# FFN hidden-sum spill (Strassen-Winograd operand halves to DRAM) and operand prefetch for the output projection

A Trainium2 kernel in Tile, reviewed for correctness before it was run.

## The reference

~~~python
import math
import jax, jax.numpy as jnp
from jax import lax
import numpy as np
D_MODEL = 1024
BATCH = 1
SEQ = 1024
DEPTH = 1
PLE_DIM = 256
D_FF = 2816
EPS = 1e-6
GLA_HEADS = 4
GLA_DK = 128
GLA_DV = 256
GLA_LOWRANK = 16
GLA_TAU = 16.0
GLA_CHUNK = 64
DSA_HEADS = 8
DSA_LATENT = 128
IDX_HEADS = 8
IDX_DIM = 64
TOPK_MAX = 256
Q_BLOCK = 128
REL_BUCKETS = 32
REL_MAX_DIST = 128
IN_SIZES = (
    GLA_HEADS * GLA_DK,
    GLA_HEADS * GLA_DK,
    GLA_HEADS * GLA_DV,
    GLA_HEADS * GLA_DV,
    GLA_LOWRANK,
    DSA_HEADS * DSA_LATENT,
    DSA_LATENT,
    IDX_HEADS * IDX_DIM,
    IDX_DIM,
    IDX_HEADS,
    2 * D_MODEL,
)
D_IN = sum(IN_SIZES)
kernel_name = "gla_dsa_parallel_hybrid_macaron"
def rms_norm(x, g):
    xf = x.astype(jnp.float32)
    y = xf * lax.rsqrt(jnp.mean(xf * xf, axis=-1, keepdims=True) + EPS)
    return (y * g.astype(jnp.float32)).astype(x.dtype)
def swiglu(x, w_in, w_out):
    gate, up = jnp.split(x @ w_in, 2, axis=-1)
    return (jax.nn.silu(gate) * up) @ w_out
def t5_bucket(dist):
    max_exact = REL_BUCKETS // 2
    d = jnp.maximum(dist, 0)
    ratio = jnp.maximum(d, 1).astype(jnp.float32) / max_exact
    large = max_exact + (jnp.log(ratio) / math.log(REL_MAX_DIST / max_exact)
                         * (REL_BUCKETS - max_exact)).astype(jnp.int32)
    large = jnp.minimum(large, REL_BUCKETS - 1)
    return jnp.where(d < max_exact, d, large)
def gla_chunked(q, k, v, log_a):
    B, H, S, dk = q.shape
    dv = v.shape[-1]
    C = GLA_CHUNK
    N = S // C
    def to_chunks(t):
        return jnp.moveaxis(t.reshape(B, H, N, C, t.shape[-1]), 2, 0)
    causal = jnp.tril(jnp.ones((C, C), dtype=bool))[:, :, None]
    def step(state, inp):
        qi, ki, vi, gi = inp
        b = jnp.cumsum(gi.astype(jnp.float32), axis=2)
        o_inter = jnp.einsum('bhtd,bhde->bhte', qi * jnp.exp(b), state)
        diff = b[:, :, :, None, :] - b[:, :, None, :, :]
        decay = jnp.exp(jnp.where(causal, diff, -jnp.inf))
        scores = jnp.einsum('bhtd,bhsd,bhtsd->bhts', qi, ki, decay)
        o_intra = jnp.einsum('bhts,bhse->bhte', scores, vi)
        b_last = b[:, :, -1:, :]
        k_dec = ki * jnp.exp(b_last - b)
        new_state = (jnp.exp(b_last[:, :, 0, :])[..., None] * state
                     + jnp.einsum('bhsd,bhse->bhde', k_dec, vi))
        return new_state, o_inter + o_intra
    state0 = jnp.zeros((B, H, dk, dv), jnp.float32)
    _, out = lax.scan(step, state0, (to_chunks(q), to_chunks(k), to_chunks(v), to_chunks(log_a)))
    return jnp.moveaxis(out, 0, 2).reshape(B, H, S, dv)
def dsa_attention(q, c_kv, q_idx, k_idx, w_idx, rel_bias):
    B, S, H, dc = q.shape
    top_k = min(TOPK_MAX, S // 4)
    nb = S // Q_BLOCK
    key_pos = jnp.arange(S, dtype=jnp.int32)
    bidx = jnp.arange(B)[:, None, None]
    def blocks(t):
        return jnp.moveaxis(t.reshape(B, nb, Q_BLOCK, *t.shape[2:]), 1, 0)
    def one_block(args):
        blk, qb, qib, wb = args
        q_pos = blk * Q_BLOCK + jnp.arange(Q_BLOCK, dtype=jnp.int32)
        dots = jnp.einsum('bthd,bsd->bths', qib, k_idx).astype(jnp.float32) * (IDX_DIM ** -0.5)
        w = wb.astype(jnp.float32) * (IDX_HEADS ** -0.5)
        score = jnp.einsum('bths,bth->bts', jax.nn.relu(dots), w)
        causal = key_pos[None, :] <= q_pos[:, None]
        score = jnp.where(causal[None], score, -jnp.inf)
        _, sel = lax.top_k(score, top_k)
        valid = sel <= q_pos[None, :, None]
        kv_sel = c_kv[bidx, sel]
        bias = rel_bias[t5_bucket(q_pos[None, :, None] - sel)]
        logits = (jnp.einsum('bthc,btkc->bthk', qb, kv_sel).astype(jnp.float32) * (dc ** -0.5)
                  + jnp.moveaxis(bias, -1, 2).astype(jnp.float32))
        logits = jnp.where(valid[:, :, None, :], logits, -jnp.inf)
        probs = jax.nn.softmax(logits, axis=-1)
        return jnp.einsum('bthk,btkc->bthc', probs.astype(kv_sel.dtype), kv_sel)
    out = lax.map(one_block, (jnp.arange(nb, dtype=jnp.int32), blocks(q), blocks(q_idx), blocks(w_idx)))
    return jnp.moveaxis(out, 0, 1).reshape(B, S, H, dc)
def hybrid_mixer(u, w_in, alpha_w, alpha_b, gla_norm_g, gla_w_out, ckv_g, dsa_w_out, rel_bias, w_out):
    B, S, _ = u.shape
    split_pts = np.cumsum(IN_SIZES)[:-1].tolist()
    (gq, gk, gv, gr, ga, dq, dkv, iq, ik, iw, gates) = jnp.split(u @ w_in, split_pts, axis=-1)
    def heads(t, n):
        return t.reshape(B, S, n, -1).transpose(0, 2, 1, 3)
    log_a = jax.nn.log_sigmoid((ga @ alpha_w + alpha_b).astype(jnp.float32)) / GLA_TAU
    o = gla_chunked(heads(gq, GLA_HEADS) * (GLA_DK ** -0.5), heads(gk, GLA_HEADS),
                    heads(gv, GLA_HEADS), heads(log_a, GLA_HEADS))
    o = rms_norm(o, gla_norm_g.reshape(GLA_HEADS, 1, GLA_DV)).astype(u.dtype)
    o = o.transpose(0, 2, 1, 3).reshape(B, S, GLA_HEADS * GLA_DV) * jax.nn.silu(gr)
    y_gla = o @ gla_w_out
    c_kv = rms_norm(dkv, ckv_g)
    od = dsa_attention(dq.reshape(B, S, DSA_HEADS, DSA_LATENT), c_kv,
                       iq.reshape(B, S, IDX_HEADS, IDX_DIM), ik, iw, rel_bias)
    y_dsa = od.reshape(B, S, DSA_HEADS * DSA_LATENT) @ dsa_w_out
    g_gla, g_dsa = jnp.split(jax.nn.sigmoid(gates), 2, axis=-1)
    return (g_gla * y_gla + g_dsa * y_dsa) @ w_out
def setup_inputs(seed: int = 0) -> dict:
    key = jax.random.key(seed)
    ks = jax.random.split(key, 24)
    L, D, F = DEPTH, D_MODEL, D_FF
    def dense(k, shape, fan_in):
        return jax.random.normal(k, shape, jnp.float32) * (fan_in ** -0.5)
    def gain(k, shape):
        return 1.0 + 0.05 * jax.random.normal(k, shape, jnp.float32)
    return {
        "x": jax.random.normal(ks[0], (BATCH, SEQ, D), jnp.float32),
        "p": jax.random.normal(ks[1], (DEPTH, BATCH, SEQ, PLE_DIM), jnp.float32),
        "ffn1_norm": gain(ks[2], (L, D)),
        "ffn1_w_in": dense(ks[3], (L, D, 2 * F), D),
        "ffn1_w_out": dense(ks[4], (L, F, D), F),
        "mix_norm": gain(ks[5], (L, D)),
        "mix_w_in": dense(ks[6], (L, D, D_IN), D),
        "gla_alpha_w": dense(ks[7], (L, GLA_LOWRANK, GLA_HEADS * GLA_DK), GLA_LOWRANK),
        "gla_alpha_b": 0.1 * jax.random.normal(ks[8], (L, GLA_HEADS * GLA_DK), jnp.float32),
        "gla_out_norm": gain(ks[9], (L, GLA_HEADS * GLA_DV)),
        "gla_w_out": dense(ks[10], (L, GLA_HEADS * GLA_DV, D), GLA_HEADS * GLA_DV),
        "ckv_norm": gain(ks[11], (L, DSA_LATENT)),
        "dsa_w_out": dense(ks[12], (L, DSA_HEADS * DSA_LATENT, D), DSA_HEADS * DSA_LATENT),
        "rel_bias": 0.5 * jax.random.normal(ks[13], (REL_BUCKETS, DSA_HEADS), jnp.float32),
        "mix_w_out": dense(ks[14], (L, D, D), D),
        "ffn2_norm": gain(ks[15], (L, D)),
        "ffn2_w_in": dense(ks[16], (L, D, 2 * F), D),
        "ffn2_w_out": dense(ks[17], (L, F, D), F),
        "ple_norm": gain(ks[18], (L, D)),
        "ple_w_gate": dense(ks[19], (L, D, D), D),
        "ple_w_proj": dense(ks[20], (L, PLE_DIM, D), PLE_DIM),
        "final_norm": gain(ks[21], (D,)),
    }
def reference(x, p, ffn1_norm, ffn1_w_in, ffn1_w_out, mix_norm, mix_w_in, gla_alpha_w, gla_alpha_b,
              gla_out_norm, gla_w_out, ckv_norm, dsa_w_out, rel_bias, mix_w_out, ffn2_norm, ffn2_w_in,
              ffn2_w_out, ple_norm, ple_w_gate, ple_w_proj, final_norm):
    h = x
    for i in range(DEPTH):
        h = h + 0.5 * swiglu(rms_norm(h, ffn1_norm[i]), ffn1_w_in[i], ffn1_w_out[i])
        h = h + hybrid_mixer(rms_norm(h, mix_norm[i]), mix_w_in[i], gla_alpha_w[i], gla_alpha_b[i],
                             gla_out_norm[i], gla_w_out[i], ckv_norm[i], dsa_w_out[i], rel_bias,
                             mix_w_out[i])
        h = h + 0.5 * swiglu(rms_norm(h, ffn2_norm[i]), ffn2_w_in[i], ffn2_w_out[i])
        hn = rms_norm(h, ple_norm[i])
        h = h + jax.nn.sigmoid(hn @ ple_w_gate[i]) * (p[i] @ ple_w_proj[i])
    return rms_norm(h, final_norm)
_drawn_inputs = setup_inputs
def setup_inputs(seed=0):
    import zlib
    import numpy as np
    out = dict(_drawn_inputs(seed))
    spreads = {}
    factors = {'gla_alpha_b': 4.714,
     'gla_out_norm': 11.206,
     'ckv_norm': 8.0,
     'ffn2_norm': 3.299,
     'ple_norm': 55.328}
    for name, (base, spread) in spreads.items():
        noise = np.random.default_rng([zlib.crc32(name.encode()), seed]).standard_normal(out[name].shape)
        drawn = base * np.exp(spread * noise) if base else spread * noise
        out[name] = __import__('jax').numpy.asarray(drawn.astype(out[name].dtype))
    for name, factor in factors.items():
        out[name] = (out[name] * factor).astype(out[name].dtype)
    return out
~~~

## The kernel before

This version failed with a data race:

~~~text
RaceCondition: Single-core race (core 0)
READ(ts_758) without proper synchronization with prior op WRITE(h4_255) that updates DMAHW7_49 to 16, but this READ only waited on DMAHW7_49 >= 0. Both are SDMA packets (numbered per (queue, engine) ring, over the whole run, in the order their producers registered them): prior is packets on HWDGE queue of SP (qSPDynamicHW) engines 0,1,2,3,4,5,6,7,8,9,10,11,12,13,14,15 (#7 on engine 0); current is packets on HWDGE queue of SP (qSPDynamicHW) engines 0,1,2,3,4,5,6,7,8,9,10,11,12,13,14,15 (#14 on engine 0): same ring (engine 0), but no packet from #7 up to (not including) #14 carries DMB, and a bi [cut]
Prior Instruction I-256 :  SP DMACopy out=[dt.float32@h4_255_set:[[1024, 128], [1, 1024]]] in=[dt.float32@xT_set+524288:[[1024, 128], [1, 1024]]] queue=qSPDynamicHW mode=Copy oob_is_err=True cce_op=AluOpType.bypass single_packet=False ant_dge_precooked=True  update:S[DMAHW7_49]+=16
Current Instruction I-833 :  SP DMACopy wait:S[DMAHW6_49]>=16 out=[dt.float32@d_ts1_202_set+512:[[1024, 128], [1, 512]]] in=[dt.float32@ts_758_set+512:[[1024, 128], [1, 512]]] queue=qSPDynamicHW mode=Copy oob_is_err=True cce_op=AluOpType.bypass single_packet=False ant_dge_precooked=True  update:S[DMAHW6_49]+=16
~~~

Parts that the change does not touch are left out, as marked.

~~~python
import collections
import math
from contextlib import ExitStack
import numpy as np
import concourse.bass as bass
import concourse.tile as tile
from concourse import mybir
F32 = mybir.dt.float32
FR = mybir.dt.float32r
U8 = mybir.dt.uint8
I32 = mybir.dt.int32
AF = mybir.ActivationFunctionType
ALU = mybir.AluOpType
AX = mybir.AxisListType
NOSYNC = mybir.DependencyInfo(mybir.DependencyClass.NoSync, mybir.DependencyReason.DATA)
PSUM = bass.MemoryType.PSUM
DRAM = bass.MemoryType.DRAM
P = 128
T = 1024
KD = 8
NF = 22
KP = KD // 2
FP = NF // 2
WINDOWS = ((0, 4), (4, 8), (8, 11))
ORDER = (0, 1, 2, 3, 4, 5, 6, 7)
AHEAD = 4
EPS = 1e-6
TOPK_PACE = 7.0
LAT_SHARE = 0.99
H = 4
LEVELS = (1, 2, 4, 8, 16, 32, 64)
AH = 8
SCALE = 128.0 ** -0.5
LOW31 = 2 ** 31 - 1
TINY = 2.0 ** -126
SIGNED = 6
TOPK_ROUND = 5.0
FUTURE = -2.0e38
NEG = -1.0e30
SEVEN = (1, 5, 6, 3, 7, 2, 4)
BLOCKS = ((1, 1), (2, 1), (1, 2), (2, 2)), ((1, 1), (1, 2), (2, 1), (2, 2))
BANK = {1: 0, 6: 0, 7: 0, 4: 0, 5: 1, 3: 1, 2: 2}
G1, GM, G2, GP, GF, GO = (8 * i for i in range(6))
GAB, GCK, NG = 48, 52, 53
MISC, IQ, DKV, GQ, GK, GV, DQ, GR, GT = 0, 1, 5, 6, 10, 14, 22, 30, 38
def F(ap):
    return ap.bitcast(F32)
class Layer:
# ... lines 49 to 52 left out
    def pool(self, name, bufs=1, side=None, space=None):
        kw = {}
        if space is not None:
            kw["space"] = space
        if space is not DRAM:
            kw["reuse_waits"] = "tile"
        if side is not None:
            kw["side"] = side
        cm = self.tc.tile_pool(name=name, bufs=bufs, **kw)
        return cm
    def unit(self, pool, tag, name, dtype=F32, bufs=None, shape=(P, T)):
        kw = {} if bufs is None else {"bufs": bufs}
        return pool.tile(list(shape), dtype, tag=tag, name=name, **kw)
    def banks(self, **tags):
        if self.pe is not None:
            self.pe.close()
        self.pe = ExitStack()
# ... lines 70 to 72 left out
    def psum(self, shape, dtype, tag=None, name=None):
        if tag in self.tags:
            return self.pp.tile(shape, dtype, tag=tag, name=name, bufs=self.tags[tag])
# ... lines 76 to 80 left out
        if i < own:
            return self.pg.tile(shape, dtype, tag=tag, name=name, bufs=own)
        return self.pp.tile(shape, dtype, tag=more, name=name, bufs=self.tags[more])
    def raw(self, src, kt, small=None):
        if small is not None:
            raw = small.tile([P, kt * P], F32, tag="m", name="wr")
        else:
            raw = self.wp.tile([P, kt * P], F32, tag="wr", name="wr", bufs=4)
        self.nc.sync.dma_start(raw, src)
        return raw
    def weight(self, src, kt, small=None, ac=None, eng=None, raw=None):
        nc = self.nc
        if raw is None:
            raw = self.raw(src, kt, small)
        if small is not None:
            wh, wl = (small.tile([P, kt * P], FR, tag="m", name=n) for n in ("wh", "wl"))
        else:
            wh, wl = (self.wp.tile([P, kt * P], FR, tag="w", name=n, bufs=5) for n in ("wh", "wl"))
# ... lines 99 to 101 left out
    def dense(self, src, kt, xs, w=None, halves=(0, 1), te=None, mid=None, order=None):
# ... lines 103 to 105 left out
        for i, k in enumerate(order or range(kt)):
            self.column(te, ps, (wh, wl), k, xs[k], i == 0, i == kt - 1)
            if mid is not None and i == kt - 3:
                next(mid, None)
        return [(slice(h * 512, h * 512 + 512), ps[h]) for h in halves]
    def column(self, te, ps, w, k, x, first, last):
        (wh, wl), (xh, xl) = w, x
        ks = slice(k * P, (k + 1) * P)
        for ww, moving in ((wh, (xh, xl)), (wl, (xh,))):
            for h in ps:
                for v in moving:
                    te.matmul(ps[h], ww[:, ks], v[:, h * 512:h * 512 + 512],
                              start=first and ww is wh and v is xh, stop=last and ww is wl)
    def split(self, src, pool, tag, gain=None, ac=None, eng=None):
        ac, eng = ac or self.nc.scalar, eng or self.nc.vector
        xh = pool.tile([P, T], FR, tag=tag, name="xh")
        xl = pool.tile([P, T], FR, tag=tag, name="xl")
        if gain is None:
            ac.activation(xh, src, AF.Copy)
            eng.tensor_tensor(xl, src, F(xh), op=ALU.subtract)
# ... lines 126 to 133 left out
    def rsteps(self, ss, n, out, te, direct=True, c0=0, c1=8):
        nc = self.nc
        nb = c1 - c0
        r = self.rp.tile([P, 8], F32, tag="r8", name="r8", bufs=2)[:, :nb]
# ... lines 138 to 155 left out
        rt = self.rp.tile([P, P], F32, tag="rt", name="rt", bufs=1)
        nc.vector.tensor_copy(rt[:nb, :], pt[:nb, :P])
        row = self.dr.tile([nb, P], F32, name="d_r")
# ... lines 159 to 166 left out
    def start(self, jobs, between=None):
        self.jobs, self.plain = jobs, sum(j.plain for j in jobs)
        self.loaded, self.ready, self.todo = 0, [], collections.defaultdict(list)
        self.next = (0, 0)
        self.load7(between)
    def load7(self, between=None):
        if self.loaded < len(self.jobs):
            j = self.jobs[self.loaded]
            self.loaded += 1
            for r, row in ((1, (1, 1)), (0, (2, 1))) if between else ((0, (2, 1)), (1, (1, 1))):
                t = self.wp.tile([P, 1024], F32, tag="wr", name="wr", bufs=4)
# ... lines 178 to 183 left out
    def sums7(self, job, step, eng=None):
        if job >= len(self.jobs):
            return
        j = self.jobs[job]
# ... lines 188 to 191 left out
        if p != 7:
            j.w[p] = self.wsp.tile([P, 512], F32, tag="ws", name="ws")[:, :j.n]
        (eng or self.pl).tensor_tensor(j.w[p], x, y, op=op)
    def headrest(self, src, n):
        w = self.wp.tile([P, 2, 512], FR, tag="w", name="w", bufs=5)
# ... lines 197 to 199 left out
    def split7(self):
        job, q = self.next
        if job < len(self.jobs):
            j = self.jobs[job]
            self.ready.append(self.headrest(j.blk[BLOCKS[job][q]] if j.plain else j.w[SEVEN[q]], j.n))
            self.next = (job, q + 1) if q < (3 if j.plain else 6) else (job + 1, 0)
    def seven(self, job):
        j, ps = self.jobs[job], {}
        for q, p in enumerate(SEVEN):
            at = BANK[p]
            new = at not in ps
            if new:
                ps[at] = self.psum([P, 512], F32, tag="d", name="pd")
            w = self.ready.pop(0)
            for i in range(j.n // P):
                x = j.ops[p][i]
                for ww, half in ((0, 0), (0, 1), (1, 0)):
                    self.te.matmul(ps[at], w[:, ww, i * P:(i + 1) * P], x[:, half * 512:half * 512 + 512],
                                   start=new and i == 0 and ww == 0 and half == 0,
                                   stop=(i + 1) * P == j.n and ww == 1, skip_group_check=True)
            j.done(p, ps[at])
            self.split7()
# ... lines 222 to 224 left out
            if step == 3:
                self.load7()
            for f in self.todo.pop((job, q), []):
                f()
            yield q
    def later(self, job, q, f):
        self.todo[job + q // 7, q % 7].append(f)
    def head(self, src, pool, tag, gain=None):
        o = pool.tile([P, T], FR, tag=tag, name="xo")
        if gain is None:
            self.ac.activation(o[:, :512], src, AF.Copy)
        else:
            self.ac.activation(o[:, :512], src, AF.Copy, scale=gain)
        return o
    def rest(self, o, src, gain=None):
        if gain is None:
            self.ve.tensor_tensor(o[:, 512:], src, F(o[:, :512]), op=ALU.subtract)
        else:
            self.ve.scalar_tensor_tensor(o[:, 512:], src, gain, F(o[:, :512]), op0=ALU.mult, op1=ALU.subtract)
    def part(self, src, pool, tag):
        o = self.head(src, pool, tag)
        self.rest(o, src)
        return o
    def ffn(self, x, square, R, rs, gain2, d, keep, pool, hp, xa, follow, beside=None):
        nc = self.nc
        plain = self.plain
        lo, hi = slice(0, 512), slice(512, 1024)
        self.crowded = [NF + w * KP - i for w in range(len(WINDOWS)) for i in (1, 0)]
        place = x.place
        def m(name="m"):
            return pool.tile([P, 512], F32, tag="m", name=name)
        if plain:
            self.split7()
            x.tile(0)
            self.split7()
            x.tile(1)
            self.split7()
            self.split7()
            for j in range(2, KD):
                x.tile(j)
            for j in range(KD):
                square(j, x.hs[j])
                if j == KD - 3:
                    self.split7()
            self.split7()
            self.load7()
            x.sums(5)
            x.scaled()
            x.bare(6)
            self.split7()
            self.split7()
            self.load7()
            for i in range(3):
                self.sums7(plain, i, self.ve)
            x.bare(7)
            x.bare(4)
        ops = [{p: [None] * (k1 - k0) for p in SEVEN} for k0, k1 in WINDOWS]
        H = [None] * KD
        hid, ts, sp = d["hid"], d["ts"], d["sp"]
        def apart(p, j):
            return p in (5, 6) and j < FP - 1
        def source(p, j):
            t, h = {1: (hid[2 * j], lo), 2: (hid[2 * j + 1], lo), 3: (hid[2 * j + 1], hi), 5: (ts[2 * j], lo),
                    4: (ts[2 * j], hi), 6: (ts[2 * j + 1], lo), 7: (ts[2 * j + 1], hi)}[p]
            return t[:, h]
        def dues(wi):
            k0, k1 = WINDOWS[wi]
            split = [not apart(p, j) for p in SEVEN for j in range(k0, k1)]
            n = sum(split)
            return [sum(sum(split[:c + 1]) <= min(n, -(-n * t // 12)) for c in range(len(split))) for t in range(14)]
        def feed(wi):
            k0, k1 = WINDOWS[wi]
            todo = [(p, i) for p in SEVEN for i in range(k1 - k0)]
            n, asked = len(todo), []
            def ask():
                while todo and len(asked) < 6:
                    p, i = todo.pop(0)
                    t = None
                    if not apart(p, k0 + i):
                        t = m("b")
                        nc.sync.dma_start(t, source(p, k0 + i))
                    asked.append((t, p, i))
            ask()
            yield 0
            for c in range(n):
                ask()
                t, p, i = asked.pop(0)
                if t is None:
                    pl, tag = place(p)
                    ops[wi][p][i] = o = pl.tile([P, T], FR, tag=tag, name="xo")
                    nc.sync.dma_start(F(o), sp[2 * (k0 + i) + p - 5])
                else:
                    ops[wi][p][i] = self.part(t, *place(p))
                yield c + 1
        def bring(n):
            for j in (2 * n, 2 * n + 1):
                H[j] = hp.tile([P, T], F32, tag="h", name="hr")
                nc.sync.dma_start(H[j], (keep or self.a["xT"])[j])
        us = {}
        def sums(f, at=0):
            b1, b2 = us.pop(f - 1), us.pop(f)
            def store(p, src):
                if apart(p, f // 2):
                    xh, xl = (pool.tile([P, 512], FR, tag="m", name="m") for _ in range(2))
                    self.ac.activation(xh, src, AF.Copy)
                    self.ve.tensor_tensor(xl, src, F(xh), op=ALU.subtract)
                    for h, t in ((lo, xh), (hi, xl)):
                        nc.sync.dma_start(sp[2 * (f // 2) + p - 5][:, h], F(t))
            ta, tb = (hp.tile([P, T], F32, tag="h", name="ts") for _ in range(2))
            self.later(f + 1, 2, lambda: (
                self.ve.tensor_tensor(ta[:, lo], b1[:, hi], b1[:, lo], op=ALU.subtract),
                self.pl.tensor_tensor(tb[:, hi], b2[:, hi], b1[:, hi], op=ALU.subtract)))
            part = hi if apart(5, f // 2) else slice(0, T)
            self.later(f + 1, 3, lambda: store(5, ta[:, lo]))
            self.later(f + 1, 4, lambda: self.ve.tensor_tensor(tb[:, lo], b2[:, hi], ta[:, lo], op=ALU.subtract))
            self.later(f + 1, 5, lambda: (
                self.pl.tensor_tensor(ta[:, hi], b2[:, lo], tb[:, lo], op=ALU.subtract), store(6, tb[:, lo]),
                nc.sync.dma_start(ts[f - 1][:, part], ta[:, part]), nc.sync.dma_start(ts[f][:, part], tb[:, part])))
        def hidden(f):
            g = pool.tile([P, T], F32, tag="t", name="g")
            if f == 0:
                us[f] = pool.tile([P, T], F32, tag="t", name="u")
            tt = self.ve.tensor_tensor
            def times_r(t, h):
                (self.ve if f in self.crowded else self.pl).tensor_tensor(t, t, R[:, h], op=ALU.mult)
            def final(A):
                u = us[f]
                self.ve.scalar_tensor_tensor(u[:, lo], A, 0.5, g[:, lo], op0=ALU.mult, op1=ALU.mult)
                nc.sync.dma_start(hid[f], u)
                if f % 2:
                    sums(f)
            def done(p, ps):
                if p == 5 and f:
                    us[f] = hp.tile([P, T], F32, tag="h", name="u")
                u = us.get(f)
                if p in (1, 5, 6):
                    t, h = {1: (g, lo), 5: (u, hi), 6: (g, hi)}[p]
                    self.ac.activation(t[:, h], ps, AF.Copy)
                elif p == 7:
                    tt(u[:, hi], u[:, hi], ps, op=ALU.add)
                    self.ac.activation(g[:, hi], g[:, hi], AF.Silu)
                    times_r(g[:, hi], hi)
                elif p == 4:
                    self.ve.scalar_tensor_tensor(u[:, hi], u[:, hi], 0.5, g[:, hi], op0=ALU.mult, op1=ALU.mult)
                    self.ac.activation(g[:, lo], g[:, lo], AF.Silu)
                    times_r(g[:, lo], lo)
                    self.later(f + 1, 1, lambda: final(ps))
                else:
                    h = lo if p == 2 else hi
                    tt(g[:, h], g[:, h], ps, op=ALU.add)
                    tt(g[:, h], g[:, h], R[:, h], op=ALU.mult)
            def first(p, ps):
                if p == 3:
                    held.append(ps)
                    return
                if p == 7:
                    next(rs, None)
                    done(3, held.pop())
                done(p, ps)
            held = []
            return done if f or plain else first
        def added(n, begin):
            def done(p, ps):
                i, h = {1: (0, lo), 5: (1, hi), 6: (0, hi), 3: (0, hi), 7: (1, hi), 2: (0, lo), 4: (1, lo)}[p]
                if begin and p == 1:
                    for x in (2 * n, 2 * n + 1):
                        H[x] = hp.tile([P, T], F32, tag="h", name="hr")
                t = H[2 * n + i][:, h]
                if begin and p in (1, 5, 6, 4):
                    self.ac.activation(t, ps, AF.Copy)
                else:
                    self.ve.tensor_tensor(t, t, ps, op=ALU.add)
            return done
        def late(x, h):
            t = m()
            nc.sync.dma_start(t, (keep or self.a["xT"])[x][:, h])
            self.later(NF + 2, 2 * x + (h is hi), lambda: self.ve.tensor_tensor(H[x][:, h], H[x][:, h], t, op=ALU.add))
        for f in range(plain, NF):
            self.jobs[f].ops = x.xs
        for wi in range(len(WINDOWS)):
            for n in range(KP):
                j = self.jobs[NF + wi * KP + n]
                j.ops, j.done = ops[wi], added(n, wi == 0 and n == 0)
        pps, ws = [], []
        def matmuls(f, kp, i, a, h, first, last):
            w, o, ps = ws[f][a + 1, i + 1], x.alone[2 * kp + i, h], pps[f][a, h]
            ks = slice(kp * P, (kp + 1) * P)
            for ww, v in ((0, 0), (0, 512), (1, 0)):
                self.te.matmul(ps, w[:, ww, ks], o[:, v:v + 512], start=first and ww == 0 and v == 0,
                               stop=last and ww == 1)
        def evacuate(f):
            g = pool.tile([P, T], F32, tag="t", name="g")
            u = us[f] = (pool.tile([P, T], F32, tag="t", name="u") if f + 1 < plain else
                         hp.tile([P, T], F32, tag="h", name="u"))
# ... lines 419 to 426 left out
        if plain:
            pps.append({(a, h): self.psum([P, 512], F32, tag="d", name="pd") for a in range(2) for h in (0, 512)})
            ws.append({b: self.ready.pop(0) for b in BLOCKS[0]})
            for kp in range(KP):
                for a, i in ((a, i) for a in range(2) for i in range(2)) if kp == KP - 1 else \
                        ((a, i) for i in range(2) for a in range(2)):
                    for h in (0, 512):
                        matmuls(0, kp, i, a, h, kp == 0 and i == 0, kp == KP - 1 and i == 1)
            pps.append({})
            ws.append({b: self.ready.pop(0) for b in BLOCKS[1]})
            for a, h in ((0, 0), (0, 512), (1, 0), (1, 512)):
# ... lines 438 to 446 left out
                for kp in range(KP):
                    for i in range(2):
                        matmuls(1, kp, i, a, h, kp == 0 and i == 0, kp == KP - 1 and i == 1)
            for _ in range(3):
                self.split7()
# ... lines 452 to 456 left out
        else:
            end = KD - 1
            self.later(0, 0, lambda: (x.tile(end, (0,)), x.bare(7, (KP - 1,))))
            self.later(0, 1, lambda: (x.heads(7), x.rests(7), x.tile(end, (1,))))
# ... lines 461 to 463 left out
        follow, raws, xn = list(follow), [], None
        for job in range(plain, len(self.jobs)):
            if job < NF:
                self.jobs[job].done = hidden(job)
            out = job - NF
            last = job == len(self.jobs) - 1
            if out + 1 in (0, KP, 2 * KP):
                wi = (out + 1) // KP
# ... lines 472 to 480 left out
            for q in self.seven(job):
                if feeds is not None and out + 1 not in (-1, KP - 1, 2 * KP - 1):
                    turn += 1
                    while made < min(total, due[turn], freed * turn):
                        made = next(feeds)
                    if made == total:
                        feeds = None
                if out + 2 in (0, KP, 2 * KP) and q == 5:
                    feeds = feed((out + 2) // KP)
                    next(feeds)
                if 0 <= out < KP - 1 and q == 2:
                    bring(out + 1)
                if out == 1 and q in (3, 5):
                    for h in (lo, hi):
                        late(q // 4, h)
                if out > 2 * KP and q in (2, 4):
                    j = 2 * (out - 2 * KP - 1) + (q == 4)
                    square(j, H[j])
                    if j < 2:
                        take(j)
                if last:
                    if q < len(follow):
                        raws.append(self.raw(follow[q], KD))
                    if q in (4, 6) and raws:
                        self.first.append(self.weight(None, KD, ac=self.ac, eng=self.ve, raw=raws.pop(0)))
                    take(*{0: (2,), 3: (3, 4), 5: (5,), 6: (6, 7)}.get(q, ()))
                    if q == 2 and beside is not None:
                        beside()
        for j in (KD - 2, KD - 1):
            square(j, H[j])
        return H, xn, Rn, rsn
    def squares(self, tpool):
        ss = self.unit(self.rp, "ss", "ss", bufs=1)
        R = self.unit(self.rp, "R", "R", bufs=1)
# ... lines 515 to 522 left out
    def run(self):
# ... lines 524 to 531 left out
        for nm, n in (("h", 8), ("q", 4), ("k", 4), ("v", 8), ("sgr", 8), ("dq", 8), ("gate", 16),
                      ("og", 16), ("od", 16), ("hid", NF), ("h2", KD)):
            d[nm] = [dr.tile([P, T], F32, name=f"d_{nm}{i}") for i in range(n)]
        d["sp"] = [dr.tile([P, T], F32, name=f"d_sp{i}") for i in range(2 * (FP - 1))]
        d["ts"] = [dr.tile([P, T], F32, name=f"d_ts{i}") for i in range(NF)]
        d["dkv"] = dr.tile([P, T], F32, name="d_dkv")
        d["bias"] = dr.tile([P, AH, 256], F32, name="d_bias")
        d["rel"] = dr.tile([AH, 384], F32, name="d_rel")
# ... lines 540 to 547 left out
        self.gains = cp.tile([P, NG], F32, name="gains")
# ... lines 549 to 559 left out
        self.ident = cp.tile([P, P], F32, name="ident")
        nc.sync.dma_start(self.ident, a["consts"][:, 0:128])
        self.ones = cp.tile([P, P], F32, name="ones")
        nc.vector.memset(self.ones, 1.0)
        self.mhalf = cp.tile([P, 16], F32, name="mhalf")
# ... lines 565 to 626 left out
        for half in range(2):
            cs = slice(half * 512, half * 512 + 512)
            def gate(n):
                return self.dense(a["wpg"][n], KD, xs, halves=(half,))[0][1]
# ... lines 631 to 674 left out
    def weave(self, first, second, share):
        c1 = c2 = 0.0
        while True:
            if c2 * share <= c1 * (1 - share):
                got = next(second, None)
                if got is not None:
                    c2 += got
                    continue
                c2 = math.inf
            got = next(first, None)
            if got is None:
                break
            c1 += got
        for _ in second:
            pass
    def mixer_in(self, xs, R, d, mk, mv):
# ... lines 691 to 693 left out
        cm = mk.tile([P, P], F32, name="cm")
        nc.sync.dma_start(cm, a["consts"][:, 256:384])
        self.m1 = mk.tile([P, 256], F32, name="m1")
# ... lines 697 to 707 left out
        self.misc = misc = mi.tile([P, T], F32, name="misc")
        for hs, pm in first[0]:
            nc.vector.tensor_tensor(misc[:, hs], pm, R[:, hs], op=ALU.mult)
        zero = mv.tile([P, T], F32, tag="ev", name="zero", bufs=2)
        nc.vector.memset(zero, 0.0)
        kst = mx.tile([P, T], FR, name="kst")
        kz0 = mx.tile([P, T], FR, name="kz0")
        kz1 = mx.tile([P, T], FR, name="kz1")
        klo = mx.tile([P, T], FR, tag="rl", name="klo", bufs=2)
        lo, hi = slice(0, 64), slice(64, 128)
        nc.scalar.activation(kst[lo], misc[lo], AF.Copy)
        nc.scalar.activation(kz0[lo], misc[lo], AF.Copy)
# ... lines 720 to 724 left out
        iw = mx.tile([P, 8, 8], F32, name="iw")
        sc = [None, None] + [mk.tile([P, (b + 1) * P], F32, name=f"sc{b}") for b in range(2, 8)]
        self.sc = sc
        def index_query(n):
            q = mv.tile([P, T], F32, tag="ev", name="iq", bufs=2)
            for hs, pq in proj(IQ + n) if n else first[1]:
                nc.vector.tensor_tensor(q[:, hs], pq, R[:, hs], op=ALU.mult)
            qh = [mx.tile([P, T], FR, tag="qh", name="qh", bufs=4) for _ in range(2)]
            ql = mx.tile([P, T], FR, tag="ql", name="ql", bufs=2)
# ... lines 734 to 740 left out
        def index_score(n, qh, ql):
            for b in range(2, 8):
                nk = (b + 1) * P
                bs = slice(b * P, (b + 1) * P)
                for i in range(2):
                    h = 2 * n + i
# ... lines 747 to 754 left out
                    r = mx.tile([P, T], F32, tag="rl", name="relu", bufs=2)
# ... lines 756 to 773 left out
        dkv = mv.tile([P, T], F32, tag="ev", name="dkv", bufs=2)
# ... lines 775 to 779 left out
        rounds = self.topk(sc, cm, mv)
        todo = []
        for h in range(H):
            todo += [(GQ + h, d["q"][h], "q"), (GK + h, d["k"][h], None)]
            todo += [(GV + i, d["v"][i], None) for i in (2 * h, 2 * h + 1)]
            todo += [(GR + i, d["sgr"][i], AF.Silu) for i in (2 * h, 2 * h + 1)]
        todo += [(DQ + i, d["dq"][i], None) for i in range(8)]
        gp = eg.enter_context(self.pool("gl"))
        gla = self.gla(d, gp)
        spent = 0.0
        for t, _ in enumerate(self.project(todo, xs, R, mv)):
            while spent < TOPK_PACE * (t + 1):
                got = next(rounds, None)
                if got is None:
                    break
                spent += got
            if t < 24 and t % 6 == 5:
                while next(gla):
                    pass
        for _ in rounds:
            pass
        eg.close()
    def topk(self, sc, cm, mv):
# ... lines 803 to 805 left out
        def small(name, dtype=F32):
            return mv.tile([P, 6], dtype, name=f"k_{name}")
# ... lines 808 to 810 left out
        junk = [mv.tile([P, T], U8, name=f"k_junk{i}") for i in range(2)]
# ... lines 812 to 819 left out
        def count(bit, signed):
            blocks = by_sign if signed else range(2, SIGNED)
            c = slice(blocks[0] - 2, blocks[-1] - 1)
            if bit < 31:
                ve.tensor_scalar(cand[:, c], key[:, c], 1 << bit, None, op0=ALU.bitwise_or)
                ve.tensor_tensor(ti[:, c], cand[:, c], flip[:, c], op=ALU.bitwise_xor)
            for b in blocks:
                x, n = slice(b - 2, b - 1), (b + 1) * P
                if signed:
                    nc.scalar.activation(junk[1][:, :n], sc[b], AF.Sign, bias=t[:, x], accum_out=s[:, x])
# ... lines 830 to 832 left out
        def update(bit, signed):
            c = slice(SIGNED - 2, 6) if signed else slice(0, SIGNED - 2)
            ve.tensor_tensor(t[:, c], s[:, c], thr[:, c], op=ALU.is_ge)
            ve.tensor_scalar(inc[:, c], t[:, c], -2.0 ** 31 if bit == 31 else 2.0 ** bit, None, op0=ALU.mult)
# ... lines 837 to 843 left out
        for bit in range(31, -1, -1):
# ... lines 845 to 849 left out
            yield TOPK_ROUND
        c = slice(SIGNED - 2, 6)
        nc.vector.tensor_scalar(flip[:, c], flip[:, c], -2 ** 31, None, op0=ALU.bitwise_xor)
        junk = junk[0]
# ... lines 854 to 871 left out
        for b in bl:
            n, c = (b + 1) * P, slice(b - 2, b - 1)
            nc.vector.tensor_scalar(junk[:, :n], sc[b], nx[:, c], None, op0=ALU.is_ge, op1=ALU.add,
                                    accum_out=s[:, c])
# ... lines 876 to 878 left out
        for b in bl:
            n, c = (b + 1) * P, slice(b - 2, b - 1)
            le = junk[:, :n]
            eq, cum = (mv.tile([P, T], F32, tag="ev", name=nm, bufs=2)[:, :n] for nm in ("eq", "cum"))
# ... lines 883 to 890 left out
    def project(self, todo, xs, R, mv):
        nc = self.nc
        for w, dst, kind in todo:
            z = mv.tile([P, T], F32, tag="ev", name="z", bufs=2)
            for hs, pz in self.dense(self.a["wm"][w], KD, xs):
                if kind == "q":
                    nc.vector.scalar_tensor_tensor(z[:, hs], pz, SCALE, R[:, hs], op0=ALU.mult, op1=ALU.mult)
                else:
                    nc.vector.tensor_tensor(z[:, hs], pz, R[:, hs], op=ALU.mult)
            if kind is not None and kind != "q":
                nc.scalar.activation(z, z, kind)
            nc.sync.dma_start(dst, z)
            yield 10.4
    def gla(self, d, gp):
        nc, a = self.nc, self.a
        c8 = "p (c t) -> p c t"
        lm = gp.tile([P, len(LEVELS), 64], U8, name="lm")
        lf = gp.tile([P, len(LEVELS) * 64], F32, tag="A", name="lf", bufs=1)
        nc.sync.dma_start(lf, a["consts"][:, 1024:])
        nc.vector.tensor_copy(lm, lf.rearrange("p (l t) -> p l t", t=64))
        aw = gp.tile([P, H * P], F32, name="aw")
        nc.sync.dma_start(aw, a["alpha_w"])
        BUFS = {"e": 3, "X": 2, "o": 2}
        def u(tag, shape=(P, T), dtype=F32):
            return gp.tile(list(shape), dtype, tag=tag, name=f"g_{tag}", bufs=BUFS.get(tag, 1))
        def quarters(n=P):
            for g in range(2):
                yield slice(g * 4, g * 4 + 4), self.psum([P, 4, n], F32, tag="s", name="pq"), range(4 * g, 4 * g + 4)
        for h in range(H):
            q, k = u("q"), u("k")
# ... lines 921 to 923 left out
            for g in range(2):
                gs = slice(g * 512, g * 512 + 512)
                pz = self.psum([P, 512], F32, tag="s", name="pz")
                nc.tensor.matmul(pz, aw[:, h * P:(h + 1) * P], self.misc[:, gs], start=True, stop=True)
# ... lines 928 to 933 left out
            for c in range(8):
                cs = slice(c * P, (c + 1) * P)
                nc.vector.tensor_tensor_scan(b[:, cs], self.ones, z[:, cs], 0.0, op0=ALU.mult, op1=ALU.add)
            yield 1.7
            V = u("V", shape=(P, 8, 256))
# ... lines 939 to 946 left out
            A = u("A", shape=(P, 8, P))
            for gs, pg, cc in quarters():
                for i, c in enumerate(cc):
                    cs = slice(c * P, (c + 1) * P)
                    nc.tensor.matmul(pg[:, i, :], k[:, cs], q[:, cs], start=True, stop=True)
                nc.vector.tensor_tensor(A[:, gs, :], pg, self.ident[:, None, :].broadcast_to([P, 4, P]), op=ALU.mult)
            yield 1.7
            for li, m in enumerate(LEVELS):
                nn = T // (2 * m)
                v3 = lambda t: t.rearrange("p (n j) -> p n j", j=2 * m)
                E, X = u("e"), u("X")
# ... lines 958 to 976 left out
            dec = gp.tile([P, 8], F32, tag="dec", name="dec", bufs=2)
# ... lines 978 to 992 left out
            S = u("S", shape=(P, 8, 256))
# ... lines 994 to 1004 left out
            for half in range(2):
                es = slice(half * P, (half + 1) * P)
                o = u("o", shape=(P, 8, P))
                for gs, po, cc in quarters():
                    for i, c in enumerate(cc):
                        cs = slice(c * P, (c + 1) * P)
                        nc.tensor.matmul(po[:, i, :], V[:, c, es], A[:, c, :], start=True, stop=(c == 0))
                        if c:
# ... lines 1013 to 1037 left out
    def latent(self, d, mk, at):
        nc, a = self.nc, self.a
        BUFS = {"l": 5, "pt": 4, "q": 4, "ct": 2}
        def u(tag, shape=(P, T), dtype=F32):
            return at.tile(list(shape), dtype, tag=tag, name=f"a_{tag}", bufs=BUFS.get(tag, 1))
# ... lines 1043 to 1046 left out
        J = u("l")[:, :P]
# ... lines 1048 to 1053 left out
        X = u("pt", shape=(P, 4, 256))
# ... lines 1055 to 1074 left out
        ckh = at.tile([P, 8, P], FR, name="ckh")
        ckl = at.tile([P, 8, P], FR, name="ckl")
        for g in range(2):
            pt = self.psum([P, 4, P], F32, tag="s", name="ptc")
            for c in range(4):
                cc = g * 4 + c
                nc.tensor.transpose(pt[:, c, :], dkv[:, cc * P:(cc + 1) * P], self.ident)
            gs = slice(g * 4, g * 4 + 4)
            nc.scalar.activation(ckh[:, gs, :], pt, AF.Copy)
            nc.vector.tensor_tensor(ckl[:, gs, :], pt, F(ckh[:, gs, :]), op=ALU.subtract)
        yield 4.0
        for pair in range(AH // 2):
            qs = []
            bias = at.tile([P, 2, 256], F32, tag="bias", name="bias", bufs=2)
# ... lines 1089 to 1093 left out
            for b in range(8):
                nk = (b + 1) * P
                bs = slice(b * P, (b + 1) * P)
                far = max(nk - 256, 0)
                ls = []
                for i in range(2):
# ... lines 1100 to 1109 left out
                    nm = at.tile([P, 256], F32, tag="nm", name="nm", bufs=4)
# ... lines 1111 to 1114 left out
                    st = at.tile([P, 6], F32, tag="st", name="st", bufs=4)
# ... lines 1116 to 1123 left out
                    for x, (c0, c1, p_, m_) in enumerate(parts):
                        nc.vector.tensor_tensor_reduce(out=l[:, c0:c1], in0=p_, in1=m_, scale=1.0,
                                                       scalar=(-3.4e38 if x == 0 else st[:, x - 1:x]),
                                                       op0=ALU.add, op1=ALU.max, accum_out=st[:, x:x + 1])
                    x = len(parts)
                    nc.vector.tensor_scalar(st[:, 4:5], st[:, x - 1:x], -SCALE, None, op0=ALU.mult)
                    nc.scalar.activation(l[:, :nk], l[:, :nk], AF.Exp, bias=st[:, 4:5], scale=SCALE,
# ... lines 1131 to 1138 left out
                for s0 in range(0, b + 1, 4):
# ... lines 1140 to 1142 left out
                    for s in range(s0, s1, 2):
# ... lines 1144 to 1148 left out
                        src = pt[:, :e].rearrange("p a b c -> p a (b c)")
                        xs = slice(s - s0, s - s0 + e)
                        nc.scalar.activation(ph[:, xs, :], src, AF.Copy)
                        nc.vector.tensor_tensor(pl[:, xs, :], src, F(ph[:, xs, :]), op=ALU.subtract)
# ... lines 1153 to 1157 left out
                oh = at.tile([P, 256], FR, tag="oh", name="oh", bufs=2)
                ol = at.tile([P, 256], FR, tag="ol", name="ol", bufs=2)
# ... lines 1160 to 1166 left out
    def reload(self, src, pool):
        nc = self.nc
        xs = []
        for j in range(KD):
            xh = pool.tile([P, T], FR, tag="x", name="xh")
            xl = pool.tile([P, T], FR, tag="x", name="xl")
# ... lines 1173 to 1176 left out
    def mixer_out(self, d, mg, xp, yp, hp, x, square, begin):
# ... lines 1178 to 1180 left out
        for n in range(KD):
            g = mg.tile([P, T], F32, tag="t", name="g")
            nc.sync.dma_start(g, d["gate"][n])
            y = hp.tile([P, T], F32, tag="h", name=f"y{n}")
# ... lines 1185 to 1188 left out
        for n in range(KD):
            g = mg.tile([P, T], F32, tag="t", name="g")
# ... lines 1191 to 1197 left out
        for n in range(KD):
# ... lines 1199 to 1202 left out
            h = hs[n] = hp.tile([P, T], F32, tag="h", name=f"hm{n}")
# ... lines 1204 to 1215 left out
            x.tile(n)
# ... lines 1217 to 1223 left out
class _InOrder:
    def __init__(self, tc, eng):
        self.tc, self.eng, self.last = tc, eng, None
    def __getattr__(self, name):
        def call(*args, **kw):
            ins = getattr(self.eng, name)(*args, **kw)
            if self.last is not None:
                self.tc.add_manual_dep(ins.ins, self.last, NOSYNC, reason="program order")
# ... lines 1232 to 1237 left out
class _Halves:
    def __init__(self, pool):
        self.pool, self.half = pool, None
    def tile(self, shape, dtype, tag, name):
        if self.half is None:
            t = self.pool.tile([P, T], dtype, tag="t", name=name)
# ... lines 1244 to 1247 left out
class _Operands:
# ... lines 1249 to 1253 left out
    def tile(self, j, which=(0, 1, 2)):
        lo, hi = slice(0, 512), slice(512, 1024)
        k, h, g = self.k, self.hs[j], self.gains[j]
        two = ([(1, lo)] + [(0, hi)] * self.plain) if j % 2 == 0 else [(3, hi), (2, lo)]
# ... lines 1258 to 1264 left out
    def scaled(self, kps=range(KP)):
        for c in (slice(0, 512), slice(512, 1024)):
            for kp in kps:
                t = self.hs[2 * kp][:, c]
# ... lines 1269 to 1274 left out
    def bare(self, p, kps=range(KP)):
        lo, hi = slice(0, 512), slice(512, 1024)
        for kp in kps:
            y1, y2 = self.hs[2 * kp], self.hs[2 * kp + 1]
# ... lines 1279 to 1291 left out
class _Tagged:
    def __init__(self, pool, bufs):
        self.p, self.b = pool, bufs
    def tile(self, shape, dtype, tag=None, name=None, bufs=None):
        return self.p.tile(shape, dtype, tag=tag, name=name, bufs=bufs or self.b.get(tag, 1))
# ... lines 1297 to 1301 left out
def _consts():
    i = np.arange(P)
    c = np.zeros((P, 1024 + len(LEVELS) * 64), np.float32)
    c[:, 0:128] = np.eye(P)
    c[:, 128:256] = np.eye(P)[::-1]
# ... lines 1307 to 1355 left out
def kernel(**inputs):
# ... lines 1357 to 1360 left out
    aps = {n: nc.dram_tensor(n, v.shape, mybir.dt.from_np(v.dtype), kind="ExternalInput").ap()
           for n, v in arrays.items()}
    aps["out"] = nc.dram_tensor("out", (KD, P, T), F32, kind="ExternalOutput").ap()
# ... lines 1364 to 1369 left out
~~~

## The change

The feed-forward output projection uses seven-product block multiplication. Its operand sums are therefore formed from pairs of hidden tiles, spilled to DRAM and reloaded per window. For every pair but the last, products 5 and 6 are stored already split in `sp`, so only the second half of each of its sum tiles has to go to `ts`. The edit stores the whole sum tile for the first pair, so that this store is ordered behind the writers of both halves. It also makes the prefetch limit of six count only the reloads that really hold a staging tile, so that pre-split operands no longer use up the look-ahead.

~~~diff
--- before.py
+++ after.py
@@ -296,9 +296,9 @@
             k0, k1 = WINDOWS[wi]
             todo = [(p, i) for p in SEVEN for i in range(k1 - k0)]
             n, asked = len(todo), []
             def ask():
-                while todo and len(asked) < 6:
+                while todo and sum(t is not None for t, _, _ in asked) < 6:
                     p, i = todo.pop(0)
                     t = None
                     if not apart(p, k0 + i):
                         t = m("b")
@@ -333,9 +333,9 @@
             ta, tb = (hp.tile([P, T], F32, tag="h", name="ts") for _ in range(2))
             self.later(f + 1, 2, lambda: (
                 self.ve.tensor_tensor(ta[:, lo], b1[:, hi], b1[:, lo], op=ALU.subtract),
                 self.pl.tensor_tensor(tb[:, hi], b2[:, hi], b1[:, hi], op=ALU.subtract)))
-            part = hi if apart(5, f // 2) else slice(0, T)
+            part = hi if apart(5, f // 2) and f > 1 else slice(0, T)
             self.later(f + 1, 3, lambda: store(5, ta[:, lo]))
             self.later(f + 1, 4, lambda: self.ve.tensor_tensor(tb[:, lo], b2[:, hi], ta[:, lo], op=ALU.subtract))
             self.later(f + 1, 5, lambda: (
                 self.pl.tensor_tensor(ta[:, hi], b2[:, lo], tb[:, lo], op=ALU.subtract), store(6, tb[:, lo]),
~~~

## The check

The check is the build for the chip, then a run in the instruction-level simulator with its race detector on. The run must end, and the outputs must be finite and agree with the reference within bounds. The ways it can end:

A. it passes
B. a data race: two accesses to the same memory (SBUF, PSUM or DRAM) that nothing orders, a PSUM bank conflict among them
C. a semaphore race: a wait that different increments can meet, or an increment or clear that is not ordered with a wait and can change what the wait sees
D. deadlock or hang: instructions wait on each other for ever, whether the build finds the cycle, the simulator stops, or the run times out
E. NaN or inf turns up in an output or on the way
F. wrong values: finite, but they differ from the reference by more than the check allows
G. a read of memory that was never written or still holds another tile's data, or an access out of bounds
H. the build refuses the kernel: no space, an operand or instruction that the hardware rules do not allow, or a check of the builder such as low-precision accumulation
I. the chip stops the program with an error

## The review, before the run

**What the earlier report says.** I-833 is the store `ts[1][:, hi] <- tb[:, hi]`. Its only wait is its own lane, `DMAHW6 >= 16`. It is packet #14 on the SP ring, with the load of `h4` at #7. A store ordered after `pl.tensor_tensor(tb[:, hi], b2[:, hi], b1[:, hi])` would carry the h4 load in its clock through Pool, and would come after far more DMAs. The store appears to have had no writer of `tb[:, hi]` traced before it. That is a missing write, not a missing wait.

**Where the write could vanish.** `seven` runs `for f in self.todo.pop((job, q), []): f()`. `sums(f)` registers work at `(f+1, 2)` through `(f+1, 5)`. Called at step 1, as `hidden` does through `later(f + 1, 1, ...)`, all four entries run. Called from step 2, its `(f+1, 2)` entry goes into a fresh list that nobody pops. `sums(f, at=0)` has an `at` that its body never uses, which suggests a caller that starts at another step. The plain-path caller for f = 1 is in omitted lines.

**Counting ids.** Tiles and instructions share one counter: `h4_255`, then I-256. `tb` is 758 and its store is 833, 75 ids later.
- Each product of job 2 costs 12 matmuls and 3 ids for `split7`, plus its `done` and any PSUM tile.
- From the end of step 1, steps 2 to 5 cost 69. The deferred work up to and including the store adds 18, so at least 87. That is too many.
- From the end of step 2, with the step-2 entry lost, steps 3 to 5 cost 53 and the deferred work 16, so 69. Three two-id `sums7` calls would give 75.

So f = 1 very probably calls `sums` at step 2, and both writes in that entry are dropped: `ta[:, lo]` on VectorE and `tb[:, hi]` on Pool.

**Effect of the edit.** With `f > 1` added, f = 1 stores all of `ta` and `tb`. The `ts[1]` store now depends on VectorE's `tb[:, lo]`, so it waits behind h4's release and the reported race should go. The data is still missing:
- `store(5, ta[:, lo])` makes ScalarE and VectorE read `ta[:, lo]`.
- `tb[:, lo] = b2[:, hi] - ta[:, lo]` reads it again.
- The wider stores now read the unwritten halves of both tiles.

The slots come from tag "h", which held the x tiles. ScalarE runs in order and has probably read all eight x tiles through `head`, so its read of `ta[:, lo]` should be ordered after their loads. It should therefore fail as a read of another tile's bytes, not as a race. A second race remains possible if that slot's last writer was an engine ScalarE had not observed.

**Checked and found safe.**
- For f ≥ 3, `sums` runs from step 1 of job f+1, so steps 2 to 5 all execute.
- Order in `ask`: entries are still appended and popped in `todo` order, and every iteration shrinks `todo`, so it terminates.
- The cap on staging tiles is still six. Entries with `t is None` hold no tile.
- Feed 0 starts in job 20 after step 5. The last pre-split store is for f = 19, at that same step before the feed. For f = 21 `apart` is false. So the stores come before the prefetch in tag "m".
- For apart pairs `ts` is read only in its `hi` half, by products 4 and 7, so the extra lo columns are harmless.
- SBUF size, PSUM banks and dtypes do not change.

**Least trusted place:** the first pair's `sums`, where `ta[:, lo]` and `tb[:, hi]` seem to have no producer.

Chances: A 10%, B 21%, C 1%, D 3%, E 6%, F 7%, G 50%, H 1%, I 1%.

Forecast: G

## The result

The version read memory that it had not written, or went out of bounds.

~~~text
RuntimeError: Attempt to read data for sbuf tensor ts_757 (id: 92) accessed memory that's potentially conflicting with
  - h6_259 (line 1296, 
~~~

## The repair

A later version passed the same check. Against the failing version:

~~~diff
--- before.py
+++ after.py
@@ -325,25 +325,25 @@
             b1, b2 = us.pop(f - 1), us.pop(f)
             def store(p, src):
                 if apart(p, f // 2):
                     xh, xl = (pool.tile([P, 512], FR, tag="m", name="m") for _ in range(2))
                     self.ac.activation(xh, src, AF.Copy)
                     self.ve.tensor_tensor(xl, src, F(xh), op=ALU.subtract)
                     for h, t in ((lo, xh), (hi, xl)):
                         nc.sync.dma_start(sp[2 * (f // 2) + p - 5][:, h], F(t))
             ta, tb = (hp.tile([P, T], F32, tag="h", name="ts") for _ in range(2))
-            self.later(f + 1, 2, lambda: (
+            self.later(f + 1, at + 2, lambda: (
                 self.ve.tensor_tensor(ta[:, lo], b1[:, hi], b1[:, lo], op=ALU.subtract),
                 self.pl.tensor_tensor(tb[:, hi], b2[:, hi], b1[:, hi], op=ALU.subtract)))
-            part = hi if apart(5, f // 2) and f > 1 else slice(0, T)
-            self.later(f + 1, 3, lambda: store(5, ta[:, lo]))
-            self.later(f + 1, 4, lambda: self.ve.tensor_tensor(tb[:, lo], b2[:, hi], ta[:, lo], op=ALU.subtract))
-            self.later(f + 1, 5, lambda: (
+            part = hi if apart(5, f // 2) else slice(0, T)
+            self.later(f + 1, at + 3, lambda: store(5, ta[:, lo]))
+            self.later(f + 1, at + 4, lambda: self.ve.tensor_tensor(tb[:, lo], b2[:, hi], ta[:, lo], op=ALU.subtract))
+            self.later(f + 1, at + 5, lambda: (
                 self.pl.tensor_tensor(ta[:, hi], b2[:, lo], tb[:, lo], op=ALU.subtract), store(6, tb[:, lo]),
                 nc.sync.dma_start(ts[f - 1][:, part], ta[:, part]), nc.sync.dma_start(ts[f][:, part], tb[:, part])))
         def hidden(f):
             g = pool.tile([P, T], F32, tag="t", name="g")
             if f == 0:
                 us[f] = pool.tile([P, T], F32, tag="t", name="u")
             tt = self.ve.tensor_tensor
             def times_r(t, h):
                 (self.ve if f in self.crowded else self.pl).tensor_tensor(t, t, R[:, h], op=ALU.mult)
~~~

## Why

The fault is a deferred write that never executes. `sums` takes a parameter `at=0`, and in the failing version its body does not use it. It always registers its work at `self.later(f + 1, 2, ...)`, then 3, 4 and 5.

`later` appends to `self.todo[job, step]`. `seven` empties each list once, with `for f in self.todo.pop((job, q), []):`. If `sums` is called while that loop runs, or after it, the append goes into a fresh list for a key that is not popped again. That work is lost without any message.

For f ≥ 3, and for f = 1 where there are no plain jobs, the caller is `final`, run from step 1 of job f+1, so all four entries still lie ahead. For f = 1 on the plain path the caller is in lines left out. The tool messages point to what was lost:

- In the kernel before, I-833 stores `ts_758_set+512`, the hi half of a `ts` tile, with `wait:S[DMAHW6_49]>=16` and no wait for an engine that writes `tb[:, hi]`. Nothing differs between the two versions that would shift ids this early, because the changed `ask` is first used at job 20. So `ts_757` and `ts_758` are one consecutive pair, `ta` then `tb`.
- In this version the complaint is a read of `ts_757`, whose bytes may still be those of `h6_259`.

Both fit the loss of the first lambda, the only writer of `ta[:, lo]` and of `tb[:, hi]`.

The edit `and f > 1` made `part` the whole tile for f = 1. The `ts[f]` store then covers `tb[:, lo]`, which VectorE does write, so it must wait for VectorE. That is consistent with the old race no longer being what is reported. It gave no producer to either missing half.

The widened store of `ta` is not the first bad read. It depends on Pool's `ta[:, hi]`, which reads `tb[:, lo]`, and VectorE forms that from `ta[:, lo]`. So the read reported first is probably ScalarE's in `store(5, ta[:, lo])` or that VectorE subtraction. The message is cut before it would say which.

**The repair.** The four lines with `at + 2` to `at + 5` cure the fault. They shift the whole chain to steps that are still to come, and `later` carries a step of 7 into the next job. The writes of `ta[:, lo]` and `tb[:, hi]` then execute before their readers.

Restoring `part = hi if apart(5, f // 2) else slice(0, T)` removes a workaround and cures nothing. It also shows that the narrow store was not at fault: once both halves have writers, it passes. The changed `ask` is kept in the passing version and has nothing to do with this failure.

If every caller left `at` at 0, the repair would bring back the schedule that raced. So some call passes another value.

**Not settled.** Neither the value of `at` nor the calling step is shown. I-833 exists, so the step-5 entry ran. Had the step-4 entry been lost too, nothing would write `tb` at all, and the report would not have been a read of `ta[:, lo]`. A call from step 2 or 3 therefore fits, and the review's id count favours 2.

## On a chip

The fault would do harm on a chip: with the two subtractions missing, `sp[0]`, `sp[1]`, `ts[0]` and `ts[1]` would be built from whatever an earlier "h" tile left in those bytes (or `sp[0]` not written at all, if the step-3 entry was lost as well), and the output projection would use them and give wrong values. This rests on the code alone; no chip run is shown.

## The review in hindsight

The review named the cause and the letter. What decided it was reading the first report as "a missing write, not a missing wait", and then finding how a write can vanish: `seven` pops each list once, and `sums(f, at=0)` "has an `at` that its body never uses". It also saw that the wider store gains a wait on VectorE without giving `ta[:, lo]` or `tb[:, hi]` a producer. The conflict with `h6_259` agrees with its remark that tag "h" held the x tiles.

One point was looser than it needed to be. The id count compares only calls from steps 1 and 2, with an assumed three `sums7` calls; a call from step 3 was not weighed. The missing `ta[:, lo]` write, and so the forecast, would be the same for both.

## What to carry to other kernels

When a race report shows an access that waits on no producer, look first for the producer in the instruction stream; it may never have been emitted. Widening the access until it overlaps some other write can take the race out of the report and leave the missing bytes unwritten, as here. In code that registers callbacks by step, check for each caller that every registered step still lies ahead, and treat a parameter the body does not use as a sign that some caller may need another offset.
